# A change to a kernel

A Trainium2 kernel in Tile. Each change is traced through the code before it is run; then its result is given, and at the end why.

## The inputs

From the reference program:

~~~python
D_MODEL = 1024
BATCH = 1
SEQ = 256
DEPTH = 2
HEAD_DIM = 64
A_WIDTH = D_MODEL // 2
A_HEADS = A_WIDTH // HEAD_DIM
B_WIDTH = D_MODEL - A_WIDTH
DECAY_RANK = 64
ICL_RANK = 64
GATE_RANK = 128
CONV_WIDTH = 31
GN_EPS = 64e-5
A_PROJ = 3 * A_WIDTH + DECAY_RANK + ICL_RANK + GATE_RANK
EVEN_IN = A_PROJ + 2 * B_WIDTH
C_HEADS = D_MODEL // (2 * HEAD_DIM)
ODD_IN = 3 * D_MODEL
Q_BLOCK = 128
ROPE_THETA = 10000.0
ATTN_SCALE = HEAD_DIM ** -0.5
D_FF = 2816
N_EVEN = (DEPTH + 1) // 2
N_ODD = DEPTH // 2
kernel_name = "hybrid_rwkv7_conformer_diffattn_macaron"
_drawn_inputs = setup_inputs
def setup_inputs(seed: int = 0) -> dict:
    key = jax.random.key(seed)
    ks = iter(jax.random.split(key, 40))
    f32 = jnp.float32
    def nrm(shape, scale):
        return jax.random.normal(next(ks), shape, f32) * scale
    def gain(shape):
        return 1.0 + nrm(shape, 0.02)
    return {
        "x": nrm((BATCH, SEQ, D_MODEL), 1.0),
        "ffn_norm": gain((DEPTH, 2, D_MODEL)),
        "ffn_w_gate": nrm((DEPTH, 2, D_MODEL, D_FF), D_MODEL ** -0.5),
        "ffn_w_up": nrm((DEPTH, 2, D_MODEL, D_FF), D_MODEL ** -0.5),
        "ffn_w_down": nrm((DEPTH, 2, D_FF, D_MODEL), D_FF ** -0.5),
        "mix_norm": gain((DEPTH, D_MODEL)),
        "a_w_in": nrm((N_EVEN, D_MODEL, EVEN_IN), D_MODEL ** -0.5),
        "a_mu": jax.random.uniform(next(ks), (N_EVEN, A_PROJ), f32, 0.0, 1.0),
        "a_w0": jax.random.uniform(next(ks), (N_EVEN, A_WIDTH), f32, -3.0, 1.0),
        "a_w2": nrm((N_EVEN, DECAY_RANK, A_WIDTH), DECAY_RANK ** -0.5),
        "a_a0": nrm((N_EVEN, A_WIDTH), 0.1),
        "a_a2": nrm((N_EVEN, ICL_RANK, A_WIDTH), ICL_RANK ** -0.5),
        "a_g2": nrm((N_EVEN, GATE_RANK, A_WIDTH), GATE_RANK ** -0.5),
        "a_k_k": 0.85 + nrm((N_EVEN, A_WIDTH), 0.05),
        "a_k_a": 1.0 + nrm((N_EVEN, A_WIDTH), 0.05),
        "a_r_k": nrm((N_EVEN, A_HEADS, HEAD_DIM), 0.1),
        "a_ln_w": gain((N_EVEN, A_WIDTH)),
        "a_ln_b": nrm((N_EVEN, A_WIDTH), 0.02),
        "b_glu_bias": nrm((N_EVEN, 2 * B_WIDTH), 0.02),
        "b_dw": nrm((N_EVEN, CONV_WIDTH, B_WIDTH), CONV_WIDTH ** -0.5),
        "b_dw_bias": nrm((N_EVEN, B_WIDTH), 0.02),
        "b_ln_w": gain((N_EVEN, B_WIDTH)),
        "b_ln_b": nrm((N_EVEN, B_WIDTH), 0.02),
        "e_w_out": nrm((N_EVEN, D_MODEL, D_MODEL), D_MODEL ** -0.5),
        "c_w_in": nrm((N_ODD, D_MODEL, ODD_IN), D_MODEL ** -0.5),
        "c_q_norm": gain((N_ODD, HEAD_DIM)),
        "c_k_norm": gain((N_ODD, HEAD_DIM)),
        "c_lq1": nrm((N_ODD, HEAD_DIM), 0.1),
        "c_lk1": nrm((N_ODD, HEAD_DIM), 0.1),
        "c_lq2": nrm((N_ODD, HEAD_DIM), 0.1),
        "c_lk2": nrm((N_ODD, HEAD_DIM), 0.1),
        "c_sub_norm": gain((N_ODD, 2 * HEAD_DIM)),
        "c_w_out": nrm((N_ODD, D_MODEL, D_MODEL), D_MODEL ** -0.5),
    }
def setup_inputs(seed=0):
    import zlib
    import numpy as np
    out = dict(_drawn_inputs(seed))
    spreads = {}
    factors = {'ffn_norm': 2.993,
     'a_a0': 2.996,
     'a_k_k': 8.0,
     'a_ln_w': 6.765,
     'a_ln_b': 5.001,
     'b_glu_bias': 4.594,
     'b_ln_w': 4.812,
     'b_ln_b': 4.585,
     'c_q_norm': 6.006,
     'c_k_norm': 6.487,
     'c_lk2': 8.0,
     'c_sub_norm': 5.953}
    for name, (base, spread) in spreads.items():
        noise = np.random.default_rng([zlib.crc32(name.encode()), seed]).standard_normal(out[name].shape)
        drawn = base * np.exp(spread * noise) if base else spread * noise
        out[name] = __import__('jax').numpy.asarray(drawn.astype(out[name].dtype))
    for name, factor in factors.items():
        out[name] = (out[name] * factor).astype(out[name].dtype)
    return out
~~~

## The kernel

This version passes the check below. Parts that the changes do not touch are left out, as marked.

~~~python
import math
from contextlib import ExitStack
import numpy as np
import concourse.bass as bass
import concourse.tile as tile
from concourse import mybir
from concourse._compat import with_exitstack
from concourse.masks import make_identity
F32 = mybir.dt.float32
F32R = mybir.dt.float32r
BF16 = mybir.dt.bfloat16
AF = mybir.ActivationFunctionType
ALU = mybir.AluOpType
AX = mybir.AxisListType
P = 128
D = 1024
T = 256
DT = D // P
FF = 2816
NF = FF // P
HALF = NF // 2
AW = 512
HD = 64
NH = 8
CW = 31
KAPPA = math.exp(-0.5)
LAM_INIT = 0.8 - 0.6 * math.exp(-0.3 * 1)
_PCOLS = {}
_n = 0
for _name, _w in (("ffn_norm", 32), ("mix_norm", 16), ("a_mu", 14), ("a_w0", 4), ("a_a0", 4),
                  ("a_k_k", 4), ("a_k_a", 4), ("a_r_k", 4), ("a_ln_w", 4), ("a_ln_b", 4),
                  ("b_glu_bias", 8), ("b_dw_bias", 4), ("b_ln_w", 4),
                  ("b_ln_b", 4), ("c_sub_norm", 1), ("c_lq1", 1), ("c_lk1", 1), ("c_lq2", 1),
                  ("c_lk2", 1)):
    _PCOLS[_name] = (_n, _w)
    _n += _w
NPRM = _n
_MCOLS = {}
_n = 0
for _name, _w in (("m_k", 256), ("m_1", 32), ("m_i", 32), ("m_e", 64), ("m_l", 128), ("sel", 32),
                  ("selT", 512), ("blk", 128)):
    _MCOLS[_name] = (_n, _w)
    _n += _w
NMSK = _n
def _masks():
    m = np.zeros((P, NMSK), np.float32)
    def put(name, a):
        o, w = _MCOLS[name]
        m[:a.shape[0], o:o + w] = a.reshape(a.shape[0], w)
    def level(s):
        i = np.arange(32)[:, None]
        j = np.arange(32)[None, :]
        m = (i // (2 * s) == j // (2 * s)) & (i % (2 * s) < s) & (j % (2 * s) >= s)
        return np.tile(m.astype(np.float32), (4, 1))
    i = np.arange(P)[:, None] % HD
    j = np.arange(HD)[None, :]
    put("m_k", np.concatenate([i <= j, i < j, i < j, i <= j], axis=1).astype(np.float32))
    put("m_1", level(1))
    put("m_i", np.tile(np.eye(32, dtype=np.float32), (4, 1)))
    put("m_e", np.tile(np.eye(HD, dtype=np.float32), (2, 1)))
    put("m_l", np.concatenate([level(s) for s in (2, 4, 8, 16)], axis=1))
    ch = np.arange(P)[:, None, None] // HD + 2 * np.arange(4)[None, :, None]
    sel = (ch == np.arange(NH)[None, None, :]).astype(np.float32)
    put("sel", sel)
    put("selT", sel.transpose(2, 1, 0))
    c = np.arange(P) // HD
    put("blk", (c[:, None] == c[None, :]).astype(np.float32))
    return m
A_ORDER = (6, 2, 3, 0, 1, 7, 9, 8, 10, 4, 5)
LEVEL_FILL = ((1, 0), (1, 1), (1, 1), (1, 1))
PRE_FILL, POST_FILL = 9, 6
TAPS = 4
NTAP = (CW + TAPS - 1) // TAPS
GM_FILL, CH_FILL = 1, 1
WIDE = 9
SPLIT_HEAD = 4
C_ORDER = "q0 k0 q1 v0 k1 q2 k2 q3 k3 v1 v2 v3".split()
LAG_NORM, LAG_COPY, LAG_SOFT, LAG_SC, LAG_HEAD, LAG_Y = 10.0, 0.8, 6.5, 5.0, 5.0, 2.0
@with_exitstack
def trunk(ctx: ExitStack, tc: tile.TileContext, x_in, gu_w, dn_w, ain_w, aout_w, cin_w, cout_w,
          dw_w, lora_w, g2_w, prm_in, msk_in, qk_gain, rope, out, stop=None):
    nc = tc.nc
    V, S, G, TE = nc.vector, nc.scalar, nc.gpsimd, nc.tensor
    const = ctx.enter_context(tc.tile_pool(name="const", bufs=1))
    act = ctx.enter_context(tc.tile_pool(name="act", bufs=1))
    wp = ctx.enter_context(tc.tile_pool(name="wp", bufs=1))
    tmp = ctx.enter_context(tc.tile_pool(name="tmp", bufs=1))
    psp = ctx.enter_context(tc.tile_pool(name="psp", bufs=1, space=bass.MemoryType.PSUM))
    xT = act.tile([P, DT, T], F32, name="xT")
    prm = const.tile([P, NPRM], F32, name="prm")
    nc.sync.dma_start(out=prm, in_=prm_in)
    lora = const.tile([P, AW], F32, name="lora")
    g2 = const.tile([P, AW], F32, name="g2")
    def pc(name, i):
        o, w = _PCOLS[name]
        return prm[:, o + i:o + i + 1]
    ident = const.tile([P, P], F32, name="ident")
    make_identity(nc, ident)
    ones = const.tile([P, P], F32, name="ones")
    G.memset(ones, 1.0)
    msk = const.tile([P, NMSK], F32, name="msk")
    def late_loads():
        nc.sync.dma_start(out=lora, in_=lora_w)
        nc.sync.dma_start(out=g2, in_=g2_w)
        nc.sync.dma_start(out=msk, in_=msk_in)
    def mk(name):
        o, w = _MCOLS[name]
        return msk[:, o:o + w]
    m_k = mk("m_k").rearrange("p (c a t) -> p c a t", c=2, a=2)
# ... lines 110 to 114 left out
    def mm_ps(name, shape=(P, 512)):
        t = psp.tile([P, 512], F32, tag="mm", bufs=4, name=name)
        return t
    specs = []
    def add_gu(i):
        for f in range(NF):
            specs.append((gu_w[i, f], 2048))
    def add_dn(i):
        for d in range(DT):
            for h in range(2):
                specs.append((dn_w[i, d, h], HALF * P))
# ... lines 126 to 143 left out
    RAW_AHEAD, SPLIT_AHEAD = 3, 1
    SPLIT = 1024
    class Parts:
        def __init__(self, parts, m):
            self.parts, self.m = parts, m
        def __getitem__(self, key):
            sl = key[1]
            i = sl.start // self.m
            return self.parts[i][:, sl.start - i * self.m:sl.stop - i * self.m]
    def emit_dma(i):
        src, n = specs[i]
        r = wp.tile([P, 2048], F32, tag="raw", bufs=3, name=f"raw{i}")
        if i == 0:
            for a in range(4):
                nc.sync.dma_start(out=xT[:, 2 * a:2 * a + 2, :], in_=x_in[:, 2 * a:2 * a + 2, :])
                nc.sync.dma_start(out=r[:, 512 * a:512 * a + 512], in_=src[:, 512 * a:512 * a + 512])
        else:
            cuts = (0, 1024, n) if i == 1 else (0, n)
            for a, b in zip(cuts[:-1], cuts[1:]):
                nc.sync.dma_start(out=r[:, a:b], in_=src[:, a:b])
        raws[i] = r
    def shared(i):
        return 129 <= i < 145
    def emit_split(i):
# ... lines 168 to 171 left out
        for a in range(0, n, m):
            b = min(a + m, n)
            h = wp.tile([P, SPLIT], F32R, tag="hi", bufs=4, name=f"hi{i}_{a}")
            l = wp.tile([P, SPLIT], F32R, tag="lo", bufs=4, name=f"lo{i}_{a}")
# ... lines 176 to 203 left out
    xhl = act.tile([P, DT, 2, T], F32R, name="xhl")
    xh, xl = xhl[:, :, 0, :], xhl[:, :, 1, :]
    ssq = act.tile([P, T], F32, name="ssq")
    def stage_x(d, gain):
        S.activation(xh[:, d, :], xT[:, d, :], AF.Copy, scale=gain)
        V.scalar_tensor_tensor(xl[:, d, :], xT[:, d, :], gain, xh[:, d, :].bitcast(F32),
                               op0=ALU.mult, op1=ALU.subtract)
    def add_sq(d, e=V):
        sq = tmp.tile([P, T], F32, tag="sq", bufs=2, name="sq")
        if d == 0:
            S.activation(ssq, xT[:, d, :], AF.Square)
        else:
            S.activation(sq, xT[:, d, :], AF.Square)
            e.tensor_tensor(ssq, ssq, sq, op=ALU.add)
    def cvec(name, val):
        t = const.tile([P, 1], F32, name=name)
        G.memset(t, val)
        return t
    eps6, eps5, epsg = cvec("eps6", 1e-6), cvec("eps5", 1e-5), cvec("epsg", 64e-5)
    zero = cvec("zero", 0.0)
    def ln_exp_table():
        tc.keep_in_program_order(S.preload_act_table_set("natural_log_exp_and_others"))
    def norm_b():
        ps = mm_ps("ps_nrm")
        TE.matmul(ps[:, :T], lhsT=ones, rhs=ssq, start=True, stop=True)
        r = tmp.tile([P, T], F32, tag="rstd", bufs=1, name="rstd")
        rsqrt(r, ps[:, :T], 1.0 / D, eps6, 1e-6)
        return r
    def rsqrt(dst, src, scale, eps, eps_val):
        shape = [dst.shape[0], dst.free_size()]
        if shape[1] > 16:
            m = tmp.tile([P, T], F32, tag="rm", bufs=1, name="rm")[:shape[0], :shape[1]]
            t = tmp.tile([P, T], F32, tag="rt", bufs=1, name="rt")[:shape[0], :shape[1]]
        else:
            m = tmp.tile([P, 16], F32, tag="rms", bufs=2, name="rms")[:shape[0], :shape[1]]
            t = tmp.tile([P, 16], F32, tag="rts", bufs=2, name="rts")[:shape[0], :shape[1]]
        S.activation(dst, src, AF.Ln, bias=eps[:shape[0]], scale=scale)
        V.tensor_scalar(m, src, -0.5 * scale, -0.5 * eps_val, op0=ALU.mult, op1=ALU.add)
        S.activation(dst, dst, AF.Exp, scale=-0.5)
        V.tensor_tensor(t, dst, dst, op=ALU.mult)
        V.tensor_tensor(t, t, m, op=ALU.mult)
        V.scalar_tensor_tensor(dst, t, 1.5, dst, op0=ALU.add, op1=ALU.mult)
    def mm3(ps, wh, wl, ah, al, k, first, last):
        TE.matmul(ps, lhsT=wh, rhs=ah, start=first, stop=False)
        TE.matmul(ps, lhsT=wh, rhs=al, start=False, stop=False)
        TE.matmul(ps, lhsT=wl, rhs=ah, start=False, stop=last)
    def ffn(i, next_gain, final=False, first=False):
        with tc.tile_pool(name="hp", bufs=1) as hp, \
                tc.tile_pool(name="fps", bufs=1, space=bass.MemoryType.PSUM) as fps:
            ffn_body(hp, fps, next_gain, final, first)
    def mm2(ps, wh, wl, ahl, first, last):
        TE.matmul(ps, lhsT=wh, rhs=ahl.rearrange("p a t -> p (a t)"), start=first, stop=False)
        TE.matmul(ps[:, :T], lhsT=wl, rhs=ahl[:, 0, :], start=False, stop=last)
    def ffn_body(hp, fps, next_gain, final, first):
        hhl = hp.tile([P, NF, 2, T], F32R, name="hhl")
        hh, hl = hhl[:, :, 0, :], hhl[:, :, 1, :]
        norm, held = [], []
        def sum_sq(d):
            sq = tmp.tile([P, T], F32, tag="sq", bufs=2, name="sq")
            G.tensor_tensor(sq if d else ssq, xT[:, d, :], xT[:, d, :], op=ALU.mult)
            if d:
                G.tensor_tensor(ssq, ssq, sq, op=ALU.add)
        def evac(f, ps):
            gu = tmp.tile([P, 2, T], F32, tag="gu", bufs=2, name="gu")
            for g in range(2):
                S.copy(gu[:, g, :], ps[g][:, T:])
                V.tensor_tensor(gu[:, g, :], gu[:, g, :], ps[g][:, :T], op=ALU.add)
            V.tensor_tensor(gu, gu, norm[0].unsqueeze(1).to_broadcast([P, 2, T]),
                            op=ALU.mult)
            sg = tmp.tile([P, T], F32, tag="silu", bufs=2, name="silu")
            S.activation(sg, gu[:, 0, :], AF.Silu)
            hf = tmp.tile([P, T], F32, tag="hf", bufs=2, name="hf")
# ... lines 276 to 278 left out
        for f in range(NF):
            wh, wl = next_w()
            ps = [mm_ps("ps_gu"), fps.tile([P, 512], F32, tag="up", bufs=4, name="ps_up")]
# ... lines 282 to 300 left out
        for d in range(DT):
            ps = mm_ps("ps_dn")
            for h in range(2):
                wh, wl = next_w()
# ... lines 305 to 308 left out
            for a in range(2):
                V.scalar_tensor_tensor(xT[:, d, :], ps[:, a * T:(a + 1) * T], 0.5, xT[:, d, :],
                                       op0=ALU.mult, op1=ALU.add)
            if final:
                nc.sync.dma_start(out=out[:, d, :], in_=xT[:, d, :])
# ... lines 314 to 316 left out
    def dump_x():
        nc.sync.dma_start(out=out, in_=xT)
    def rwkv_conv(next_gain):
        with tc.tile_pool(name="rw", bufs=1) as rw, \
                tc.tile_pool(name="wps", bufs=1, space=bass.MemoryType.PSUM) as wps:
            rwkv_conv_body(rw, wps, next_gain)
    def rwkv_conv_body(rw, wps, next_gain):
        def w_ps(name):
            return wps.tile([P, 512], F32, tag="w", bufs=4, name=name)
        norm = []
        mu1 = rw.tile([P, 14], F32, name="mu1")
        o, w = _PCOLS["a_mu"]
        V.tensor_scalar(mu1, prm[:, o:o + w], -1.0, 1.0, op0=ALU.mult, op1=ALU.add)
        def wide(name, n=1024, dt=F32):
            return rw.tile([P, 1040], dt, tag="wide", bufs=WIDE, name=name)[:, :n]
        def wide2(name, dt=F32):
            return rw.tile([P, 2048], dt, tag="wide2", bufs=4, name=name)
        def strip(name, tag=None):
            return rw.tile([P, 2, NH, 32], F32, tag=tag or name, name=name)
        def tile1(name, bufs=2):
            return rw.tile([P, T], F32, tag="t1", bufs=bufs, name=name)
        def p4(t):
            return t.rearrange("p (a t) -> p a t", a=4)
        def u16(t):
            return t.rearrange("p (u t) -> p u t", u=16)
        def quarters(t):
            return [t[:, i * T:(i + 1) * T] for i in range(4)]
        lo2 = tmp.tile([P, 2, T], F32, tag="gu", bufs=2, name="lowrank")
        dst = {12: lo2[:, 0, :], 13: lo2[:, 1, :]}
        zs = [rw.tile([P, T + 1], F32, name=f"z{i}") for i in range(2)]
        for z in zs:
            G.memset(z[:, 0:1], 0.0)
        zi = [0]
        def in_parts(c, evac, order=(0, 1)):
            w, pss = [], {}
            def part(j, k0):
                if not w:
                    w.extend(next_w())
                wh, wl = w
                if k0 == 0:
                    pss[j] = mm_ps("ps_in")
                ps = pss[j]
                for k in range(k0, k0 + 2):
                    sl = slice((j * DT + k) * P, (j * DT + k + 1) * P)
                    mm3(ps[:, :T], wh[:, sl], wl[:, sl], xh[:, k, :], xl[:, k, :], k,
                        k == 0, k == DT - 1)
                if k0 + 2 == DT:
                    if not norm:
                        norm.append(norm_b())
                    evac(2 * c + j, ps)
            return [lambda j=j, k=k: part(j, k) for j in order for k in range(0, DT, 2)]
        def in_pair(c, evac, order=(0, 1)):
            for f in in_parts(c, evac, order):
                f()
        filler, rest = [], []
        def fill(n, m=0):
            for queue, count in ((filler, n), (rest, m)):
                for _ in range(min(count, len(queue))):
                    queue.pop(0)()
        def evac_a(f, ps):
            z = zs[zi[0] % 2]
            zi[0] += 1
            V.tensor_tensor(z[:, 1:], ps[:, :T], norm[0], op=ALU.mult)
            S.activation(dst[f], z[:, 1:], AF.Copy, scale=mu1[:, f:f + 1])
            V.scalar_tensor_tensor(dst[f], z[:, :T], pc("a_mu", f), dst[f], op0=ALU.mult,
                                   op1=ALU.add)
        def in_wide(name, f0):
            t = wide(name)
            for i in range(4):
                dst[f0 + i] = p4(t)[:, i, :]
            return t
        TG = (NTAP - 1) * TAPS + T
        gl = rw.tile([P, 4, CW + T], F32, tag="gl", name="gl")
        G.memset(gl[:, :, :CW - 1], 0.0)
        G.memset(gl[:, :, CW - 1 + T:], 0.0)
        cv = rw.tile([P, 4, T], F32, name="cv")
        dwt, reps = {}, {}
        def conv_load(i):
            dwt[i] = rw.tile([P, 4 * NTAP * 32], F32, tag="dw", bufs=2, name="dw")
            nc.sync.dma_start(out=dwt[i], in_=dw_w[i])
        def conv_spread(i):
            r = rw.tile([P, 4, TG], F32, tag="rep", bufs=2, name="rep")
            d = tc.dram_tile([P, CW + T], F32, name=f"gl_dram{i}")
            nc.sync.dma_start(out=d, in_=gl[:, i, :])
            for j in range(TAPS):
                nc.sync.dma_start(out=r[32 * j:32 * j + 32],
                                  in_=d[:, j:j + TG].rearrange("(g c) t -> c g t", g=4))
            reps[i] = r
        u1 = {}
        nlnw, nlnb = rw.tile([P, 4], F32, name="nlnw"), rw.tile([P, 4], F32, name="nlnb")
# ... lines 407 to 409 left out
        nbias = rw.tile([P, 4], F32, name="nbias")
        o = _PCOLS["b_glu_bias"][0] + 4
        V.tensor_scalar(nbias, prm[:, o:o + 4], -1.0, None, op0=ALU.mult)
        def ctile(name, tag="sq"):
            return tmp.tile([P, T], F32, tag=tag, bufs=2, name=name)
        def evac_b(f, ps):
            i = f - 14
            if i < 4:
                z = rw.tile([P, T], F32, tag="u1", bufs=2, name="u1")
# ... lines 419 to 421 left out
            i -= 4
            z = ctile("u2")
            V.tensor_tensor(z, ps[:, :T], norm[0], op=ALU.mult)
            S.activation(z, z, AF.Exp, bias=nbias[:, i:i + 1], scale=-1.0)
            S.activation(z, z, AF.Ln, bias=1.0)
            S.activation(z, z, AF.Exp, scale=-1.0)
            V.scalar_tensor_tensor(gl[:, i, CW - 1:CW - 1 + T], u1[i], pc("b_glu_bias", i), z,
                                   op0=ALU.add, op1=ALU.mult)
            conv_spread(i)
        in_pair(6, evac_a, (1, 0))
        sgd = rw.tile([P, T], F32, name="sgd")
        S.activation(sgd, lo2[:, 1, :], AF.Sigmoid)
        th = tmp.tile([P, T], F32, tag="hf", bufs=2, name="th")[:HD]
        S.activation(th, lo2[:HD, 0, :], AF.Tanh)
        cs, ar = wide("cs"), wide("ar")
        for out_, w, rows, rhs in ((cs, "a_w0", slice(0, HD), th), (ar, "a_a0", slice(HD, P), lo2[HD:, 0, :])):
            for h in range(2):
                ps = w_ps("ps_lr")
                for j in range(2):
                    p = 2 * h + j
                    TE.matmul(ps[:, j * T:(j + 1) * T], lhsT=lora[rows, p * P:(p + 1) * P], rhs=rhs,
                              start=True, stop=True)
                for j in range(2):
                    p = 2 * h + j
                    S.activation(p4(out_)[:, p, :], ps[:, j * T:(j + 1) * T], AF.Sigmoid,
                                 bias=pc(w, p))
        ln_exp_table()
        k = in_wide("k", 4)
        in_pair(2, evac_a)
        in_pair(3, evac_a)
        psn = w_ps("ps_kkn")
        for p in range(4):
            sq = tile1("ksq")
            S.activation(sq, p4(k)[:, p, :], AF.Square, scale=pc("a_k_k", p))
            TE.matmul(psn[:NH, :T], lhsT=sel[:, p, :], rhs=sq, start=p == 0, stop=p == 3)
        ki = tmp.tile([P, T], F32, tag="hf", bufs=2, name="ki")[:NH]
        V.tensor_scalar(ki, psn[:NH, :T], 1e-24, None, op0=ALU.max)
        S.activation(ki, ki, AF.Ln)
        S.activation(ki, ki, AF.Exp, scale=-0.5)
        ka1 = rw.tile([P, 4], F32, name="ka1")
        o, w = _PCOLS["a_k_a"]
        V.tensor_scalar(ka1, prm[:, o:o + w], -1.0, 1.0, op0=ALU.mult, op1=ALU.add)
        am = wide("am")
        for p in range(4):
            S.activation(p4(am)[:, p, :], p4(ar)[:, p, :], AF.Identity, bias=ka1[:, p:p + 1],
                         scale=pc("a_k_a", p))
        scan0 = wide("scan0")
        G.memset(scan0, 1.0)
        G.memset(u16(scan0)[:, :, 0:1], 0.0)
        V.tensor_tensor_scan(cs, scan0, cs, 0.0, op0=ALU.mult, op1=ALU.add)
        cs3 = u16(cs)
        pt = wide("pt", 1040).rearrange("p (u t) -> p u t", u=16)
        V.tensor_tensor(pt[:, :, 1:], cs3, cs3[:, :, 31:32].to_broadcast([P, 16, HD]),
                        op=ALU.subtract)
        V.tensor_scalar(pt[:, :, 0:1], cs3[:, :, 31:32], -1.0, None, op0=ALU.mult)
        cs4 = cs.rearrange("p (a c t) -> p a c t", a=4, c=4)
        ec = rw.tile([P, 4, 3], F32, name="ec")
        V.tensor_tensor(ec, cs4[:, :, 0:3, 63], cs4[:, :, 0:3, 31], op=ALU.subtract)
        V.tensor_tensor(ec, ec, cs4[:, :, 1:4, 31], op=ALU.add)
        pi = wide("pi")
        S.activation(u16(pi), pt[:, :, 1:], AF.Exp, scale=KAPPA)
        S.activation(pt, pt, AF.Exp, scale=-KAPPA)
        S.activation(ec, ec, AF.Exp, scale=-KAPPA)
        kk = wide("kk")
        for h in range(2):
            ps = w_ps("ps_kkb")
            for j in range(2):
                TE.matmul(ps[:, j * T:(j + 1) * T], lhsT=selT[:, 2 * h + j, :], rhs=ki,
                          start=True, stop=True)
            for j in range(2):
                p = 2 * h + j
                V.scalar_tensor_tensor(p4(kk)[:, p, :], p4(k)[:, p, :], pc("a_k_k", p),
                                       ps[:, j * T:(j + 1) * T], op0=ALU.mult, op1=ALU.mult)
        V.tensor_tensor(k, k, am, op=ALU.mult)
# ... lines 496 to 498 left out
        rat = ra.rearrange("p u a t -> p u (a t)")
        pair = lambda t: t.rearrange("p (u c t) -> p u c t", u=8, c=2)
        V.tensor_tensor(kb[:, :, 0::3, :], pair(k), pair(pi), op=ALU.mult)
        V.tensor_tensor(kb[:, :, 1:3, :], pair(kk), pair(ar), op=ALU.mult)
# ... lines 503 to 507 left out
        r = in_wide("r", 0)
        in_pair(0, evac_a)
        in_pair(1, evac_a)
        for cp in range(2):
            V.tensor_tensor(ra_[:, :, cp, cp, :], pair(r)[:, :, cp, :], pt_[:, :, cp, 1:],
                            op=ALU.mult)
        rk = tmp.tile([P, 4, P], F32, tag="gu", bufs=2, name="rk")
# ... lines 515 to 521 left out
        def q(h):
            return slice((h % 2) * HD, (h % 2 + 1) * HD)
        def hk(c):
            return slice((c % 2) * HD, (c % 2 + 1) * HD)
        def hb(c):
            return hk(c + 1)
        def ram(h, c):
            return rat[q(h), (h // 2) * 4 + c, :]
# ... lines 530 to 532 left out
        def g8(t):
            return t.rearrange("p (g h t) -> p g h t", g=2, h=NH)
        kbt = [wide(f"kbt{g}").rearrange("p (c h t) -> p c h t", c=2, h=NH) for g in range(2)]
        aa = wide2("aa").rearrange("p (g h n t) -> p g h n t", g=2, h=NH, n=2)
        av = aa[:, :, :, 0, :]
        def kb_tok(g, cp):
            ps = w_ps("ps_tok")
            for p in range(4):
                TE.transpose(ps[:, p * P:(p + 1) * P],
                             kb[:, 2 * p + g, 2 * cp:2 * cp + 2, :].rearrange("p s t -> p (s t)"), ident)
            S.copy(kbt[g][:, cp], ps.rearrange("p (h t) -> p h t", h=NH))
        def a_tok(g, cp):
            ps = w_ps("ps_tok")
            for p in range(4):
                TE.transpose(ps[:, p * P:(p + 1) * P], rat[:, 4 * p + 2 * g + cp, :], ident)
            S.copy(aa[hb(cp), g, :, 1, :], ps[hb(cp)].rearrange("p (h t) -> p h t", h=NH))
        def v_tok(g):
            fill(max(0, len(filler) - after_v[0]))
            ps = w_ps("ps_tok")
            for p in range(4):
                TE.transpose(ps[:, p * P:(p + 1) * P], p4(v)[:, p, g * P:(g + 1) * P], ident)
            for cp in range(2):
                S.copy(vg[g][hk(cp), cp], ps[hk(cp)].rearrange("p (h t) -> p h t", h=NH))
        rest += [lambda g=g, cp=cp: kb_tok(g, cp) for g in range(2) for cp in range(2)]
        rest += [lambda g=g, cp=cp: a_tok(g, cp) for g in range(2) for cp in range(2) if g + cp]
        vg = [wide(f"vg{g}").rearrange("p (c h t) -> p c h t", c=2, h=NH) for g in range(2)]
        tt = wide("tt").rearrange("p (g h t) -> p g h t", g=2, h=NH)
        gt = wide("gt")
        def av_part(g):
            ps = w_ps("ps_av")
            for h in range(NH):
                for cp in range(2):
                    TE.matmul(ps[hb(cp), h * HD:(h + 1) * HD], lhsT=akb[g][hk(cp), h, cp, 1 - cp, :],
                              rhs=vg[g][hk(cp), cp, h, :], start=True, stop=True)
            S.copy(av[:, g], ps.rearrange("p (h t) -> p h t", h=NH))
        def bon_part(h):
            ps = w_ps("ps_bon")
            for j in range(2):
                p = 2 * h + j
                TE.matmul(ps[:, j * T:(j + 1) * T], lhsT=rk[:, p, :], rhs=p4(r)[:, p, :],
                          start=True, stop=True)
            V.tensor_tensor(bon[:, h * 512:(h + 1) * 512], ps, v[:, h * 512:(h + 1) * 512],
                            op=ALU.mult)
            for p in (2 * h, 2 * h + 1):
                S.activation(p4(bon)[:, p, :], p4(bon)[:, p, :], AF.Identity, bias=pc("a_ln_b", p))
            sl = slice(h * 512, (h + 1) * 512)
            G.tensor_tensor(bon[:, sl], bon[:, sl], gt[:, sl], op=ALU.mult)
            for p in (2 * h, 2 * h + 1):
                S.activation(p4(gt)[:, p, :], p4(gt)[:, p, :], AF.Copy, scale=pc("a_ln_w", p))
        def gate_part(h):
            ps = w_ps("ps_g")
            for j in range(2):
                p = 2 * h + j
                TE.matmul(ps[:, j * T:(j + 1) * T], lhsT=g2[:, p * P:(p + 1) * P], rhs=sgd,
                          start=True, stop=True)
            sl = slice(h * 512, (h + 1) * 512)
            S.copy(gt[:, sl], ps)
        rest += [lambda: gate_part(0), lambda: gate_part(1)]
        rest += [lambda: v_tok(0), lambda: v_tok(1)]
        bon = wide("bon")
        rest += [lambda: av_part(0), lambda: av_part(1)]
        rest += [lambda: bon_part(0), lambda: bon_part(1)]
        cps = {}
        def conv_part(i, half):
            if not half:
                cps[i] = mm_ps("ps_cv")
            hm = NTAP // 2
            for m in range(half * hm, half * hm + hm):
                for g in range(4):
                    o = (g * NTAP + m) * 32
                    TE.matmul(cps[i][32 * g:32 * g + 32, :T], lhsT=dwt[i][:, o:o + 32],
                              rhs=reps[i][:, g, TAPS * m:TAPS * m + T], start=m == 0,
                              stop=m == NTAP - 1)
            if half:
                S.activation(cv[:, i, :], cps[i][:, :T], AF.Identity, bias=pc("b_dw_bias", i))
                if i + 2 < 4:
                    conv_load(i + 2)
        yh2, yl2 = [], []
        def ln_sum(t):
            u = rw.tile([P, 2, T], F32, tag="u2", name="lnu")
            V.tensor_tensor(u, t[:, 0:2, :], t[:, 2:4, :], op=ALU.add)
            V.tensor_tensor(u[:, 0, :], u[:, 0, :], u[:, 1, :], op=ALU.add)
            ps = mm_ps("ps_ln")
            TE.matmul(ps[:, :T], lhsT=ones, rhs=u[:, 0, :], start=True, stop=True)
            return ps
        def ln_mean():
            ps = ln_sum(cv)
            mb = ctile("lnmean", "silu")
            S.activation(mb, ps[:, :T], AF.Copy, scale=1.0 / AW)
            V.tensor_tensor(cv, cv, mb.unsqueeze(1).to_broadcast([P, 4, T]), op=ALU.subtract)
        def ln_var():
            yh2.extend(quarters(rw.tile([P, 4 * T], F32R, tag="gl", name="yhb")))
            yl2.extend(quarters(wide("ylb", dt=F32R)))
            sq = wide("lnsq")
            S.activation(sq, cv.rearrange("p a t -> p (a t)"), AF.Square)
            ps = ln_sum(p4(sq))
            rl = ctile("lnr", "silu")
            rsqrt(rl, ps[:, :T], 1.0 / AW, eps5, 1e-5)
            for i in range(4):
                z = cv[:, i, :]
                V.tensor_tensor(z, z, rl, op=ALU.mult)
                e = ctile("sig")
                S.activation(e, z, AF.Exp, bias=nlnb[:, i:i + 1], scale=nlnw[:, i:i + 1])
                V.tensor_scalar(z, z, pc("b_ln_w", i), pc("b_ln_b", i), op0=ALU.mult, op1=ALU.add)
                S.activation(e, e, AF.Ln, bias=1.0)
                S.activation(e, e, AF.Exp, scale=-1.0)
                V.tensor_tensor(z, z, e, op=ALU.mult)
                S.copy(yh2[i], z)
                V.tensor_tensor(yl2[i], z, yh2[i].bitcast(F32), op=ALU.subtract)
        wop = {}
        def op_part(half, d):
            ah, al = (yh, yl) if half else (yh2, yl2)
            j = d % 4
            if not j:
                wop[0] = next_w()
            wh, wl = wop[0]
            ps = mm_ps("ps_op")
            for k in range(4):
                sl = slice((j * 4 + k) * P, (j * 4 + k + 1) * P)
                mm3(ps[:, :T], wh[:, sl], wl[:, sl], ah[k], al[k], k, k == 0, k == 3)
            V.tensor_tensor(xT[:, d, :], ps[:, :T], xT[:, d, :], op=ALU.add)
            if half:
                stage_x(d, next_gain(d))
                add_sq(d)
        conv = [lambda i=i, h=h: conv_part(i, h) for i in range(4) for h in range(2)]
        filler += in_parts(8, evac_b) + in_parts(10, evac_b) + conv[:4]
        filler += in_parts(4, evac_a) + conv[4:] + in_parts(5, evac_a)
        late = [ln_mean, ln_var] + [lambda d=d: op_part(0, d) for d in range(DT)]
        filler += late
        after_v = [len(late)]
        with tc.manual_schedule(engines={mybir.EngineType.PE}):
            fill(PRE_FILL)
            for g in range(2):
                for n in range(2):
                    pss = [w_ps("ps_sc"), w_ps("ps_sc")]
                    for m in range(2):
                        for cp in range(2):
                            for hp in range(2):
                                h = 4 * n + 2 * m + hp
                                u = (h // 2) * 2 + g
                                lhs = kb[q(h), u, 2 * cp:2 * cp + 2, :]
                                TE.matmul(pss[hp][:, (2 * m + cp) * P:(2 * m + cp + 1) * P], lhsT=lhs,
                                          rhs=ram(h, 2 * g + cp), start=True, stop=True)
                    for hp in range(2):
                        V.tensor_tensor(
                            akb[g][:, 4 * n + hp:4 * n + 4:2],
                            pss[hp].rearrange("p (h c a t) -> p h c a t", h=2, c=2, a=2),
                            m_k.unsqueeze(1).to_broadcast([P, 2, 2, 2, HD]), op=ALU.mult)
            fill(POST_FILL)
            def quad(i):
                return slice(32 * i, 32 * i + 32)
            ns, n_, tc_, t_ = strip("ns", "wm"), strip("n_"), strip("tc_"), strip("t_")
            wm = strip("wm")
            flat = lambda t, g: t[:, g].rearrange("p h t -> p (h t)")
            for g in range(2):
                for i in range(4):
                    S.copy(ns[quad(i), g],
                           akb[g][quad(i), :, 1 - i // 2, i // 2, 32 * (i % 2):32 * (i % 2) + 32])
                V.tensor_tensor(tc_[:, g], ns[:, g], m_1.unsqueeze(1).to_broadcast([P, NH, 32]),
                                op=ALU.mult)
                V.transpose(flat(n_, g), flat(ns, g))
                V.tensor_tensor(tc_[:, g], tc_[:, g], m_i.unsqueeze(1).to_broadcast([P, NH, 32]),
                                op=ALU.add)
                V.transpose(flat(t_, g), flat(tc_, g))
            def strips(ps, g, lhs, rhs):
                for h in range(NH):
                    for i in range(4):
                        TE.matmul(ps[quad(i), h * 32:(h + 1) * 32], lhsT=lhs[quad(i), g, h, :],
                                  rhs=rhs[quad(i), g, h, :], start=True, stop=True)
                return ps[:, :T].rearrange("p (h t) -> p h t", h=NH)
            for lv in range(4):
                for g in range(2):
                    ps = strips(w_ps("ps_w"), g, n_, tc_)
                    V.tensor_tensor(wm[:, g], ps, m_l[:, lv, :].unsqueeze(1).to_broadcast([P, NH, 32]),
                                    op=ALU.mult)
                    fill(*LEVEL_FILL[lv])
                for g in range(2):
                    ps = strips(w_ps("ps_t"), g, t_, wm)
                    V.tensor_tensor(tc_[:, g], tc_[:, g], ps, op=ALU.add)
                    V.transpose(flat(t_, g), flat(tc_, g))
                    fill(*LEVEL_FILL[lv])
            for half in range(2):
                sl = slice(64 * half + 32, 64 * half + 64)
                G.memset(tt[sl, :, :, 0:32], 0.0)
            for g in range(2):
# ... lines 718 to 720 left out
                for h in range(NH):
                    for half in range(2):
                        TE.matmul(ps[quad(2 * half + 1), h * 32:(h + 1) * 32],
                                  lhsT=akb[g][quad(2 * half), h, 1 - half, half, 32:64],
                                  rhs=t_[quad(2 * half), g, h, :], start=True, stop=True)
                for half in range(2):
                    i = quad(2 * half + 1)
                    V.tensor_copy(wm[i, g], ps[i, :T].rearrange("p (h t) -> p h t", h=NH))
                fill(1, 1)
            for g in range(2):
                ps = w_ps("ps_t5")
                for h in range(NH):
                    for half in range(2):
                        TE.matmul(ps[quad(2 * half), h * 32:(h + 1) * 32],
                                  lhsT=wm[quad(2 * half + 1), g, h, :],
                                  rhs=tc_[quad(2 * half + 1), g, h, :], start=True, stop=True)
                for half in range(2):
                    i = quad(2 * half)
                    V.tensor_copy(tt[i, g, :, 32:64], ps[i, :T].rearrange("p (h t) -> p h t", h=NH))
                fill(1, 1)
            fill(0, max(0, len(rest) - 2))
            ma = g8(wide("ma"))
            for g in range(2):
                for b in range(2):
                    ps = w_ps("ps_gm")
                    hs = slice(4 * b, 4 * b + 4)
                    for h in range(4 * b, 4 * b + 4):
                        for c in range(2 * g, 2 * g + 2):
                            n = 2 if c else 1
                            o = (h % 4) * P
                            TE.matmul(ps[hb(c), o:o + n * HD], lhsT=tt[hb(c), g, h, :],
                                      rhs=aa[hb(c), g, h, 0:n, :], start=True, stop=True)
                    pn = ps.rearrange("p (h n t) -> p h n t", h=4, n=2)
                    S.copy(vg[g][hb(0), 0, hs], pn[hb(0), :, 0, :])
# ... lines 755 to 760 left out
            def half_ps(t, i):
                return t[:, i * T:(i + 1) * T]
            def p_a(t):
                return t.rearrange("p (a t) -> p a t", a=4)
            def kbv(c, ps):
                for h in range(NH):
                    TE.matmul(ps[q(h), (h // 2) * HD:(h // 2 + 1) * HD],
                              lhsT=kbt[c // 2][:, c % 2, h, :], rhs=vg[c // 2][:, c % 2, h, :],
                              start=h < 2 or c == 0, stop=c == 0)
            pm = rw.tile([P, 2, 4, HD], F32, tag="n_", name="pm")
            def bm(c, ps):
                for h in range(NH):
                    TE.matmul(ps[q(h), (h // 2) * HD:(h // 2 + 1) * HD],
                              lhsT=ma[hb(c), c // 2, h, :], rhs=kbt[c // 2][hb(c), c % 2, h, :],
                              start=True, stop=True)
                V.tensor_tensor(pm[:, c - 1], p_a(ps), m_e.unsqueeze(1).to_broadcast([P, 4, HD]),
                                op=ALU.add)
            def rm(c, ps):
                for h in range(NH):
                    TE.matmul(ps[q(h), (h // 2) * HD:(h // 2 + 1) * HD],
                              lhsT=ma[hb(c), c // 2, h, :],
                              rhs=akb[c // 2][hb(c), h, c % 2, c % 2, :], start=True, stop=True)
                rc = ra[:, :, c % 2].rearrange("p (a c) t -> p a c t", a=4)[:, :, c]
                V.tensor_tensor(rc, p_a(ps), rc, op=ALU.add)
            states = {}
            def step(c, ps):
                s = rw.tile([P, 4, HD], F32, tag="state", bufs=3, name="state")
                if c:
                    for h in range(NH):
                        TE.matmul(ps[q(h), (h // 2) * HD:(h // 2 + 1) * HD],
                                  lhsT=pm[q(h), c - 1, h // 2, :], rhs=states[c][q(h), h // 2, :],
                                  start=False, stop=h >= NH - 2)
                V.tensor_tensor(s, p_a(ps), ec[:, :, c:c + 1].to_broadcast([P, 4, HD]), op=ALU.mult)
                states[c + 1] = s
            def y_own(g):
                pss = [w_ps("ps_yb"), w_ps("ps_yb")]
                for h in range(NH):
                    for cp in range(2):
                        o = (h // 2) * HD
                        TE.matmul(pss[h % 2][hk(cp), o:o + HD], lhsT=akb[g][:, h, cp, cp, :],
                                  rhs=vg[g][:, cp, h, :], start=h < 2 or g + cp == 0, stop=g + cp == 0)
                return [p[:, :T] for p in pss]
            def y_state(c, pss):
                for n in range(4):
                    for hp in range(2):
                        TE.matmul(pss[hp][hk(c), n * HD:(n + 1) * HD],
                                  lhsT=ra[q(hp), 4 * n + c, c % 2, :], rhs=states[c][q(hp), n, :],
                                  start=False, stop=n == 3)
# ... lines 809 to 825 left out
            y_state(3, y1)
            fill(len(filler))
        ln_exp_table()
        ya = wide("ya")
        yhl = wide2("yhl", dt=F32R)
        yah, yal = yhl[:, :4 * T], yhl[:, 4 * T:]
        yh, yl = quarters(yah), quarters(yal)
        for g in range(2):
            y = [p.rearrange("p (h t) -> p h t", h=4) for p in (y0, y1)[g]]
            yg = rw.tile([P, 4, 2, HD], F32, tag=("tc_", "t_")[g], name="yg")
            mean = rw.tile([P, 2, 4], F32, tag="gn", bufs=4, name="gmean")
            for hp in range(2):
                V.tensor_reduce(mean[:, hp], y[hp], axis=AX.X, op=ALU.add)
            V.tensor_scalar(mean, mean, 1.0 / HD, None, op0=ALU.mult)
            for hp in range(2):
# ... lines 841 to 844 left out
            sq = tmp.tile([P, NH, HD], F32, tag="gu", bufs=2, name="gsq")
            S.activation(sq, y8, AF.Square)
            var = rw.tile([P, NH], F32, tag="gn", bufs=4, name="gvar")
            V.tensor_reduce(var, sq, axis=AX.X, op=ALU.add)
            rs = rw.tile([P, NH], F32, tag="gn", bufs=4, name="grs")
            rsqrt(rs, var, 1.0 / HD, epsg, 64e-5)
# ... lines 851 to 854 left out
            for h in range((1, 2)[g]):
                hs = slice(h * 4 // (1, 2)[g], (h + 1) * 4 // (1, 2)[g])
                cols = lambda t: p4(t)[:, hs, g * P:(g + 1) * P]
                V.tensor_tensor(cols(ya), p4(ps)[:, hs], cols(gt), op=ALU.mult)
                V.tensor_tensor(cols(ya), cols(ya), cols(bon), op=ALU.add)
                S.copy(cols(yah), cols(ya))
                V.tensor_tensor(cols(yal), cols(ya), cols(yah).bitcast(F32), op=ALU.subtract)
        for d in range(DT):
            op_part(1, d)
    def attention(next_gain):
        with tc.tile_pool(name="at", bufs=1) as at, \
                tc.tile_pool(name="aps", bufs=1, space=bass.MemoryType.PSUM) as aps:
            attention_body(at, aps, next_gain)
    def attention_body(at, aps, next_gain):
        lq = at.tile([P, 2], F32, name="lq")
        G.memset(lq, 0.0)
        nlam = at.tile([P, 1], F32, name="nlam")
        V.tensor_tensor(lq[:HD, 0:1], pc("c_lq1", 0)[:HD], pc("c_lk1", 0)[:HD], op=ALU.mult)
        V.tensor_tensor(lq[:HD, 1:2], pc("c_lq2", 0)[:HD], pc("c_lk2", 0)[:HD], op=ALU.mult)
        gn = at.tile([P, 2, HD], F32, name="gn")
        nc.scalar.dma_start(out=gn, in_=qk_gain.unsqueeze(0).to_broadcast([P, 2, HD]))
        rp = at.tile([P, 2, 2, 32], F32, name="rp")
        nc.scalar.dma_start(out=rp, in_=rope)
        ctab = at.tile([P, 2, 2, HD], F32, name="ctab")
        stab = at.tile([P, 2, 2, HD], F32, name="stab")
# ... lines 880 to 887 left out
        cmask = at.tile([P, P], BF16, name="cmask")
# ... lines 889 to 891 left out
        idb = at.tile([P, P], BF16, name="idb")
        V.tensor_copy(idb, ident)
        sub = at.tile([P, 1], F32, name="sub")
        V.tensor_scalar(sub, pc("c_sub_norm", 0), 1.0 - LAM_INIT, None, op0=ALU.mult)
        yh = [at.tile([P, T], F32R, name=f"oh{i}") for i in range(DT)]
        yl = [at.tile([P, T], F32R, name=f"ol{i}") for i in range(DT)]
        vv = at.tile([P, 2, D], F32, name="vv")
        aT = at.tile([P, NH, 3, P], F32, name="aT")
        def t_ps(name):
            return aps.tile([P, 512], F32, tag="t", bufs=2, name=name)
# ... lines 902 to 904 left out
        def pe(us):
            clock[0] += us
        def t_ready(t):
            return max(t, t_free[0])
        def t_take(hold):
            t_free.pop(0)
            t_free.append(clock[0] + hold)
# ... lines 912 to 926 left out
        def spawn(gen):
            chains.append([lambda: 0.0, gen])
        def proj_pieces(done):
            w = []
            def piece(k, i):
                if not w:
                    w.extend(next_w())
                    w.append(mm_ps("ps_qkv"))
                wh, wl, ps = w
                o = ps[:, i * T:(i + 1) * T]
                xs = slice(i * P, (i + 1) * P)
                sl = slice(k * T, (k + 1) * T)
                last = k == DT - 1 and i == 1
                TE.matmul(o, lhsT=xh[:, k, xs], rhs=wh[:, sl], start=k + i == 0, stop=False)
                TE.matmul(o, lhsT=xh[:, k, xs], rhs=wl[:, sl], start=False, stop=False)
                TE.matmul(o, lhsT=xl[:, k, xs], rhs=wh[:, sl], start=False, stop=last)
                pe(0.32)
                if last:
                    done(ps)
            for k in range(DT):
                for i in range(2):
                    queue.append((lambda: 0.0, lambda k=k, i=i: piece(k, i)))
        def lam():
            yield lambda: 9.0
            ps = mm_ps("ps_lam")
            TE.matmul(ps[:, :2], lhsT=ones, rhs=lq, start=True, stop=True)
            le = at.tile([P, 2], F32, name="le")
            S.activation(le, ps[:, :2], AF.Exp)
            V.tensor_tensor(nlam, le[:, 1:2], le[:, 0:1], op=ALU.subtract)
            V.tensor_scalar(nlam, nlam, -LAM_INIT, None, op0=ALU.add)
        rst = at.tile([P, 2], F32, name="rst")
        rst2 = at.tile([P, 2], F32, name="rst2")
        def token_norm():
            ps = mm_ps("ps_nrm")
            for i in range(2):
                TE.matmul(ps[:, 2 * i:2 * i + 2], lhsT=ssq[:, i * P:(i + 1) * P], rhs=ones[:, :2],
                          start=True, stop=True)
            rsqrt(rst, ps[:, 0:4:2], 1.0 / D, eps6, 1e-6)
            V.tensor_tensor(rst2, rst, rst, op=ALU.mult)
            V.tensor_scalar(rst2, rst2, 1.0 / HD, None, op0=ALU.mult)
        started = []
        def rot(w, ps, dstT, done):
# ... lines 969 to 971 left out
            sq = at.tile([P, 2, 4, HD], F32, tag="zs", bufs=2, name="zs")
            S.activation(sq.rearrange("p i a t -> p (i a t)"), ps, AF.Square)
            ss = at.tile([P, 2, 4], F32, tag="ss", bufs=4, name="ss")
            V.tensor_reduce(ss, sq, axis=AX.X, op=ALU.add)
            V.tensor_tensor(ss, ss, rst2.unsqueeze(2).to_broadcast([P, 2, 4]), op=ALU.mult)
            f = at.tile([P, 2, 4], F32, tag="ss", bufs=4, name="f")
            rsqrt(f.rearrange("p i a -> p (i a)"), ss.rearrange("p i a -> p (i a)"), 1.0, eps6, 1e-6)
            V.tensor_tensor(f, f, rst.unsqueeze(2).to_broadcast([P, 2, 4]), op=ALU.mult)
            z = at.tile([P, 2, 4, HD], F32, tag="z", bufs=2, name="z")
# ... lines 981 to 984 left out
            o = at.tile([P, 2, 4, HD], F32, tag="zo", bufs=2, name="zo")
            b = at.tile([P, 2, 4, HD], F32, tag="zs", bufs=2, name="zb")
# ... lines 987 to 1007 left out
        def at_time(*keys):
            def f():
                return max(ready.get(k, 1e9) for k in keys)
            return f
        ep = at.tile([P, 4, 2, 2], F32, name="ep")
        def softmax(pair, qT, kT):
            for j in range(2):
                h = 2 * pair + j
                yield lambda: max(at_time(("q", pair), ("k", pair))(), sc_free[0])
                sc = aps.tile([P, 2, 512], F32, tag="sc", bufs=1, name="ps_sc")
# ... lines 1018 to 1029 left out
                mx = at.tile([P, 2, 2], F32, tag="sm", bufs=6, name="mx")
# ... lines 1031 to 1033 left out
                p = at.tile([P, 2, 3 * P], F32, tag="p", bufs=3, name="p")
                sm = at.tile([P, 2, 2], F32, tag="sm", bufs=6, name="sm")
# ... lines 1036 to 1040 left out
                r = at.tile([P, 2], F32, tag="sr", bufs=4, name="r")
# ... lines 1042 to 1050 left out
        def weights_t(h, p, t0):
            yield lambda: t_ready(t0)
            pt = t_ps("ps_at")
            for b in range(3):
                TE.transpose(pt[:, b * P:(b + 1) * P], p[:, 0, b * P:(b + 1) * P], ident)
            S.copy(aT[:, h], pt[:, :3 * P].rearrange("p (b t) -> p b t", b=3))
            pe(0.33)
            t_take(LAG_COPY)
            ready["a", h] = clock[0] + LAG_COPY
        def value(pair, ps):
            for i in range(2):
                S.activation(vv[:, i, pair * T:(pair + 1) * T], ps[:, i * T:(i + 1) * T], AF.Copy,
                             scale=rst[:, i:i + 1])
            ready["v", pair] = clock[0] + LAG_Y
        def attend(pair):
# ... lines 1066 to 1076 left out
            sq = at.tile([P, 4, P], F32, tag="zs", bufs=2, name="osq")
            S.activation(sq, po4, AF.Square)
            ss = at.tile([P, 4], F32, tag="sm", bufs=6, name="os")
            V.tensor_reduce(ss, sq, axis=AX.X, op=ALU.add)
            V.tensor_tensor(ss, ss, ep[:, pair].rearrange("p j i -> p (j i)"), op=ALU.add)
            rs = at.tile([P, 4], F32, tag="sm", bufs=6, name="ors")
            rsqrt(rs, ss, 1.0 / P, zero, 0.0)
            o = at.tile([P, 4, P], F32, tag="zo", bufs=2, name="o")
# ... lines 1085 to 1115 left out
        def plan(name):
            kind, pair = name[0], int(name[1])
            if kind == "v":
                proj_pieces(lambda ps: value(pair, ps))
                return
            dstT = at.tile([P, 2, T], F32, tag=kind + "T", bufs=4, name=kind + "T")
            qkT[name] = dstT
            def done():
                ready[kind, pair] = clock[0] + LAG_COPY
            proj_pieces(lambda ps: spawn(rot("qk".index(kind), ps, dstT, done)))
# ... lines 1126 to 1165 left out
    def cols(w, c):
        k, n = w.shape[-2:]
        return w.reshape(w.shape[:-2] + (k // P, P, n // c, c))
# ... lines 1169 to 1173 left out
    def pair(w):
        k, n = w.shape
        return w.reshape(DT, P, n // 256, 2, P).transpose(2, 1, 3, 0, 4).reshape(n // 256, P, 2048)
# ... lines 1177 to 1206 left out
def _emit(nc, tc, aps, out, stop=None):
    trunk(tc, aps["x"], aps["gu"], aps["dn"], aps["ain"], aps["aout"], aps["cin"], aps["cout"],
          aps["dw"], aps["lora"], aps["g2"], aps["prm"], aps["msk"], aps["gain"], aps["rope"], out, stop=stop)
def kernel(**inputs):
# ... lines 1211 to 1216 left out
    for name, arr in host.items():
        arrays[f"in_{name}_dram"] = arr
        aps[name] = nc.dram_tensor(f"in_{name}_dram", arr.shape, mybir.dt.from_np(arr.dtype),
                                   kind="ExternalInput").ap()
    out = nc.dram_tensor("out_0_dram", (P, DT, T), F32, kind="ExternalOutput").ap()
# ... lines 1222 to 1227 left out
~~~

## The check

Each version is built for the chip and then run in the instruction-level simulator with its race detector on. The run must end, and the outputs must be finite and agree with the reference within bounds. A version can fail by a data race, a semaphore race, a deadlock, NaN or inf, wrong values, a read of memory that it has not written, or a refusal by the build. The simulator fills memory that was never written with NaN and refuses most reads of bytes that still belong to an earlier tile. Tile gives a tile its slot at its first write; tiles of one tag take their slots in the order in which the code first writes them, while other ready work may be reordered; a deadlock over slots is found when the kernel is built.

## Change 1, to the kernel above

~~~diff
--- before.py
+++ after.py
@@ -67,7 +67,7 @@
     put("blk", (c[:, None] == c[None, :]).astype(np.float32))
     return m
 A_ORDER = (6, 2, 3, 0, 1, 7, 9, 8, 10, 4, 5)
-LEVEL_FILL = ((1, 0), (1, 1), (1, 1), (1, 1))
+LEVEL_FILL = ((1, 0), (2, 1), (2, 1), (1, 0))
 PRE_FILL, POST_FILL = 9, 6
 TAPS = 4
 NTAP = (CW + TAPS - 1) // TAPS
@@ -656,8 +656,10 @@
                 add_sq(d)
         conv = [lambda i=i, h=h: conv_part(i, h) for i in range(4) for h in range(2)]
         filler += in_parts(8, evac_b) + in_parts(10, evac_b) + conv[:4]
-        filler += in_parts(4, evac_a) + conv[4:] + in_parts(5, evac_a)
-        late = [ln_mean, ln_var] + [lambda d=d: op_part(0, d) for d in range(DT)]
+        last = in_parts(5, evac_a)
+        filler += in_parts(4, evac_a) + conv[4:]
+        filler += last[:3] + [ln_mean] + last[3:6] + [ln_var] + last[6:]
+        late = [lambda d=d: op_part(0, d) for d in range(DT)]
         filler += late
         after_v = [len(late)]
         with tc.manual_schedule(engines={mybir.EngineType.PE}):
~~~

### Trace

1. The hunks.
   - Hunk 1: `LEVEL_FILL` becomes ((1,0),(2,1),(2,1),(1,0)). It changes how many `filler` and `rest` entries are popped per call, and so the PE program order.
   - Hunk 2: `in_parts(5, evac_a)` is bound to `last`, with `ln_mean` after its third piece and `ln_var` after its sixth. `late` holds eight `op_part(0, d)`, and `after_v` becomes 8. Touched tags include `mm`, `w`, `wide`, `gl`, `u2`, `sq`, `silu`; the order of `next_w` is to be checked too.

2. Queue lengths. `in_parts` gives 2*4 = 8 pieces. Before: 8+8+4+8+4+8+10 = 50. After: 8+8+4+8+4+3+1+3+1+2+8 = 50. `rest` has 4+3+2+2+2+2 = 15. The fills before the levels pop 9+6 = 15 pieces either way.

3. Pops in the levels, four calls per level. Before: filler 4+12 = 16, rest 12. After: filler 4+8+8+4 = 24, rest 8. So 39 filler pieces are gone, the last being `last[5]`, and rest has passed four `kb_tok`, three `a_tok` and `gate_part(0)`. The four `fill(1, 1)` calls that follow pop:
   - `ln_var`, `gate_part(1)`;
   - `last[6]`, `v_tok(0)`;
   - `op_part(0,0)`, `v_tok(1)`;
   - `op_part(0,1)`, `av_part(0)`.

4. Does `v_tok(0)` transpose v before it is complete? `fill(max(0, len(filler) - after_v[0]))` sees nine left and pops one, `last[7]`. That piece has `k0 + 2 == DT` and calls `evac_a(11, ps)`, the last quarter of v. The transposes are issued afterwards and Tile adds the data wait. With `after_v` at 8 the two moved entries are counted correctly.

5. Does `ln_mean` read `cv` early? It sits after `conv[4:]`, whose last entry is `conv_part(3, 1)` writing `cv[:, 3, :]`. All four slices have writers ahead. `ln_var` follows `ln_mean` by four positions, so the subtraction into `cv` precedes the square.

6. Weight order. `last[0]` calls `next_w()` once and keeps `w` for all eight pieces; `ln_mean` and `ln_var` call none. `op_part(0, 0)` is the next caller, after `last[7]`. `A_ORDER` ends 4, 5, so the stream still matches.

7. PSUM `mm`, four banks. `ln_mean` comes inside the j=0 accumulation and `ln_var` inside j=1. Each takes its own tile from `mm_ps("ps_ln")`. The Trainium skill's PSUM page says a starting matmul clears written bits over its bank and quadrants; live tiles have separate banks, so the open group keeps its bits. One open projection plus one `ps_ln` makes two banks, and the `norm` entry was appended long before.

8. Tag `gl`: `yhb` reuses the slot of `gl`, whose last readers are the `conv_spread` DMAs from `evac_b`. The last of those pieces are among the first 16 filler entries, well ahead of `ln_var`. `lnu` is one slot, consumed by its matmul before the second use. That closes.

9. Tag `wide`, nine slots. New first-write order after the kbt tiles and v: gt, tt, lnsq, ylb, vg0, vg1, ma, bon. Counting r and v as wide, live before vg are r, v, kbt0, kbt1, gt, tt, ylb, with lnsq short: 8. At vg1, lnsq is gone: 9. Is ma then blocked? It would need tt, whose last readers are the four `ps_gm` groups, or ylb, held to `op_part(0, 7)`.

10. The same count on the passing order gives r, v, kbt0, kbt1, gt, vg0, vg1, ylb, tt = 9 and then bon as a tenth, with both `ps_bon` held while only about six `op_part` are ahead. That version builds, so the count has at least one slot too many; the declaration of v lies in omitted lines. With one fewer, the new order is 8 at vg1, ma is ninth, and bon waits for tt.

11. Follow that wait. Up to two `ps_bon` tiles hold two of four `w` banks. The other two serve the gm groups, whose evacuations into `vg` and `ma` have slots. The gm matmuls finish, tt is released and bon gets its slot. Nothing in gm reads bon, so no cycle closes.

12. Are both `bon_part` entries still issued? After step 3 rest holds `av_part(1)`, `bon_part(0)` and `bon_part(1)`. `fill(0, max(0, len(rest) - 2))` pops the first. The remaining two must be popped in the omitted lines, through fills near `GM_FILL` or `CH_FILL`; the line explicitly keeps two entries for later. The printed tail drains only `filler`. This is not provable here, but the reserve of two only makes sense with such pops.

13. `av_part(1)` must precede gm, since gm reads `aa[..., 0:n, :]`. The fill quoted in step 12 issues it just before `ma`, so both av halves exist.

14. Weighing: values, weight order and banks close. The riskiest new access is the read of `bon` in `cols(bon)`, now depending on later rest pops, together with the wide slot passed from tt. The `len(rest) - 2` line and the gm release of tt support both. The forecast is a pass, with slot deadlock as the main remaining danger.

Verdict before the run: it passes the check (chance of passing: 72 in 100).

### Result

The version deadlocked.

~~~text
DeadlockException: Deadlock detected!
Tile raw54_4334 (needed by I-4335, InstDMACopy from kernel.py::163) is waiting for a slot of tag 'raw' of pool 'wp' (bufs=3); all of that tag's slots are held by raw51_3460, raw52_3849, raw53_4094.
Tile hi51_1024_4100 (needed by I-4102, InstTensorCopy from kernel.py::184) is waiting for a slot of tag 'hi' of pool 'wp' (bufs=4); all of that tag's slots are held by hi49_1024_3466, hi50_0_3851, hi50_1024_3855, hi51_0_4096.
Tile ma_3949 (needed by I-3961, InstTensorCopy from kernel.py::759) is waiting for a slot of tag 'wide' of pool 'rw' (bufs=9); all of that tag's slots are held by gt_2616, kbt0_2610, kbt1_2611, r_2310, tt_2615, v_2609, vg0_2613, vg1_2614, ylb_3728.
Tile ps_gm_4009 (needed by I-4010, InstMatmult from kernel.py::753) is waiting for a slot of tag 'w' of pool 'wps' (bufs=4); all of that tag's slots are held by ps_bon_3988, ps_gm_3950, ps_gm_3962, ps_gm_3997.
If the tiles on a line above must be live at the same time, raise bufs= for their tag or give some of them another tag.
  line 1224, in kernel: with tile.TileContext(nc, schedule_with_timeline_sim=True) as tc:
~~~

## Trying a fix

`ma_3949` lacks a `wide` slot; `ps_gm_4009` lacks a `w` bank, held by three earlier `ps_gm` and `ps_bon_3988`. Freeing tt needs the blocked fourth gm group; freeing ylb needs later `op_part` entries. `bon`, first written after `ma`, waits behind it and keeps `ps_bon_3988`. The last `LEVEL_FILL` entry (1, 0) sets this off: rest pops fall from 12 to 8, so `fill(0, max(0, len(rest) - 2))` issues only `av_part(1)` and leaves both `bon_part` entries for later, likely the left-out gm fill. Before, all 15 rest entries preceded gm: the matmuls of `bon_part(1)` ended r, `bon` took its slot, and the products ended v, leaving one for `ma`. The `raw` and `hi` lines follow the stalled PE order. One repair is to issue both bon parts before gm; draining rest there keeps the new fills.

~~~diff
--- before.py
+++ after.py
@@ -741,5 +741,5 @@
                     V.tensor_copy(tt[i, g, :, 32:64], ps[i, :T].rearrange("p (h t) -> p h t", h=NH))
                 fill(1, 1)
-            fill(0, max(0, len(rest) - 2))
+            fill(0, len(rest))
             ma = g8(wide("ma"))
             for g in range(2):
~~~

Nine wide tiles are live: r, v, kbt0, kbt1, gt, tt, vg0, vg1 and ylb. Two `ps_bon` tiles fit the four `w` banks, their matmuls free r for `bon`, and the products then free v for `ma`, with two banks left for gm. Both gate parts and both v tiles come earlier. Only two `op_part` entries now precede gm instead of four, so ylb and the `hi` tiles live longer; the left-out chain fills are the remaining risk, a small one. Chance of passing: 88 in 100.

The patched version passed the check.

The pass confirms that issuing both `bon_part` entries before the gm groups frees the slot that `ma` needs; the patched version was not run on a chip. The patch cures the fault for the check, and both hunks of the change stay. It gives up the reserve of two `rest` entries, so the last three are issued back to back before gm. The fill inside the gm loop is in left-out lines, but the message numbers `ps_bon_3988` between `ps_gm_3962` and `ps_gm_3997`, so one bon part was issued between those groups. That the other one follows the fourth group is inferred.

## Why change 1 failed

By the stated slot behaviour, tiles of one tag are first written in code order. The work that releases a slot may come after the waiting tile in the code, but where no other slot of the tag can come free it must not depend on that tile's blocked write, whether through data, the fixed order of an engine (as under `manual_schedule`), the order of the tag or the slots of another tag. Here the three `ps_gm` tiles wait for `ma`, and `ps_bon_3988` waits for `bon`, which comes after `ma`. Together they hold all four `w` banks, so the fourth gm group, which would release `tt`, cannot start. Before the change, 12 `rest` pops in the levels and three in the next calls put both `bon_part` entries ahead of `ma`. With 8 in the levels, that protection depended on the reserve in the later fill.

On a chip. The build stops while the instructions are being ordered, so no program exists and nothing reaches a chip.

The trace in hindsight. Step 9 reached the right nine holders and asked the right question. Step 10 then threw the count away: "the count has at least one slot too many", because the passing version builds. The count was right. What was missing was the release: both `bon_part` matmuls are the last readers of `r` and need no `bon` slot themselves, so `bon` can follow into that slot. The patched version relies on the same release.

Step 11 built on the missing slot and assumed that evacuations into `ma` had one. It asked whether gm reads `bon`, and not whether gm's own banks wait for `ma`, and the `ps_bon` bank for `bon` behind it. Step 14's support from "the gm release of tt" falls with it. Step 12 took the reserve of two as harmless, though it decides on which side of `ma` those matmuls fall.

Step 10's "about six `op_part`" is also wrong: in the passing order four come before the gm loop, two of them by `bon_part(0)`. Step 3's "Before: filler 4+12 = 16" misses the fill inside `v_tok(0)`. In the passing order that entry is popped by the second call of the last level, with 21 `filler` entries left and `after_v` at 10, and pops 11 more, so the levels pop 27. Step 2 and step 3's counts for the new version recount correctly.

To carry over. When a change to fill counts moves queued work past a tile's first write, list the tag's holders there and find, for each, whether its last reader can still run while that first write waits. If the same count seems to exceed `bufs` in the passing order, find the release that makes it fit before discarding the count.
